# A change to a kernel

A Trainium2 kernel in raw Bass. Each change is traced through the code before it is run; then its result is given, and at the end why.

## The inputs

From the reference program:

~~~python
D_MODEL = 1024
BATCH = 1
SEQ = 1024
DEPTH = 1
DEC_BATCH = 8
DEC_SEQ = 1
PAST_LEN = 1024
PAGE_SIZE = 128
M_HEADS = 4
M_DQK = 64
M_DV = 128
M_CHUNK = 64
GATE_CAP = 15.0
N_HEADS = 8
N_KV = 2
HEAD_DIM = 64
HPG = N_HEADS // N_KV
CMP_BLOCK = 32
SEL_BLOCK = 64
TOP_K = 16
WINDOW = 512
Q_BLOCK = 128
ROPE_DIM = HEAD_DIM // 4
ROPE_THETA = 500000.0
D_FF = ((8 * D_MODEL // 3 + 255) // 256) * 256
EPS = 1e-6
NEG = -1e30
MQK = M_HEADS * M_DQK
MV = M_HEADS * M_DV
NQ = N_HEADS * HEAD_DIM
NKV = N_KV * HEAD_DIM
SPLITS = (('mq', MQK), ('mk', MQK), ('mv', MV), ('mo', MV), ('mi', M_HEADS), ('mf', M_HEADS),
          ('nq', NQ), ('nkv', 6 * NKV), ('ng', 3 * N_HEADS), ('ga', D_MODEL), ('gb', D_MODEL))
D_IN = sum(n for _, n in SPLITS)
kernel_name = 'hybrid_mlstm_nsa_decode_step'
~~~

The reference program's inputs, by name, type and shape:

~~~text
x_prompt: float32 [1, 1024, 1024]
x_sample: float32 [8, 1, 1024]
c_prompt: float32 [1, 1024]
c_sample: float32 [8, 1024]
cache_cmp_kv: float32 [1, 80, 128, 2, 2, 64]
cache_slc_kv: float32 [1, 80, 128, 2, 2, 64]
cache_win_kv: float32 [1, 8, 512, 2, 2, 64]
state_mlstm_C: float32 [1, 8, 4, 64, 128]
state_mlstm_n: float32 [1, 8, 4, 64]
state_mlstm_m: float32 [1, 8, 4]
page_table: int32 [8, 8]
g_pre_mix: float32 [1, 1024]
g_post_mix: float32 [1, 1024]
g_pre_ffn: float32 [1, 1024]
g_post_ffn: float32 [1, 1024]
w_ada: float32 [1, 1024, 6144]
b_ada: float32 [1, 6144]
w_in: float32 [1, 1024, 4896]
b_in: float32 [1, 4896]
mlstm_norm_w: float32 [1, 512]
w_cmp_k: float32 [1, 32, 64]
w_cmp_v: float32 [1, 32, 64]
w_proj_a: float32 [1, 512, 1024]
w_proj_b: float32 [1, 512, 1024]
w_out: float32 [1, 1024, 1024]
w_up: float32 [1, 1024, 5632]
w_down: float32 [1, 2816, 1024]
~~~

## The kernel

This version passes the check below. Parts that the changes do not touch are left out, as marked.

~~~python
from contextlib import ExitStack
import itertools
import numpy as np
import concourse.bass as bass
from concourse import mybir
ALU = mybir.AluOpType
ACT = mybir.ActivationFunctionType
AX = mybir.AxisListType
F32 = mybir.dt.float32
FR = mybir.dt.float32r
I32 = mybir.dt.int32
P = 128
D = 1024
KD = D // P
SEQ = 1024
NT = SEQ // P
NS = 8
TOK = SEQ + NS
TG = TOK // 3
MH, DQK, DV = 4, 64, 128
NH, NKV, HD = 8, 2, 64
HPG = NH // NKV
CAP = 15.0
CMP, SEL, WIN = 32, 64, 512
PAST, PAGE = 1024, 128
NPAGE = PAST // PAGE
NCMP = SEQ // CMP
# ... lines 28 to 31 left out
C_MQ, C_MK, C_MV, C_MO, C_MI, C_MF = 0, 256, 512, 1024, 1536, 1540
C_NQ, C_KV, C_NG, C_GA, C_GB, D_IN = 1544, 2056, 2824, 2848, 3872, 4896
MIX = C_GA
# ... lines 35 to 38 left out
NB = 45
# ... lines 40 to 73 left out
class Tally:
    def __init__(self, sem):
        self.sem, self.base, self.n, self.trip, self.per = sem, 0, 0, None, 0
# ... lines 77 to 79 left out
    def end(self, trips):
        assert self.n == self.per, f"{self.sem.name}: per trip {self.n}, not {self.per}"
# ... lines 82 to 86 left out
def build(nc, t, outs):
    (y_prompt, y_sample, cmp_prompt, slc_prompt, win_prompt, C_prompt, n_prompt, m_prompt,
     cmp_sample, slc_sample, win_sample, C_sample, n_sample, m_sample) = outs
    with ExitStack() as ctx:
        def sb(name, shape, dt=F32):
            return ctx.enter_context(nc.sbuf_tensor(name, shape, dt))
        def sem(name):
            return ctx.enter_context(nc.semaphore(name))
        ps = ctx.enter_context(nc.psum_tensor("ps", [P, 8, 512], F32))
        const = sb("const", [P, CONST.shape[1]])
        def cst(name, rows=P):
            return const[0:rows, CAT[name][0]:CAT[name][1]]
        ident = cst("ident")
# ... lines 100 to 107 left out
        ones = sb("ones", [P, P])
        mnormB = sb("mnormB", [P, MH * DV])
# ... lines 110 to 113 left out
        xn, hT, arena = (place[n] for n in ("xn_", "hT_", "arena_"))
# ... lines 115 to 140 left out
        Pm = room(0, NT, MIX)
        Ps = room(NT * MIX, MIX, rows=NS)
# ... lines 143 to 146 left out
        yaT = room(at, MH, TOK)
# ... lines 148 to 150 left out
        def take(rows, *shape):
            nonlocal at
            v = room(at, *shape, rows=rows)
            at += int(np.prod(shape))
            return v
        at = NT * MIX + 2 * MIX + 2 * KD * BW
        gate = take(P, 9, 8)
        gi, lf, gtmp = take(P, 36), take(P, 36), take(P, 36)
        iR, fR, bR, aR, AR, nmxR, eiR, emR, ainR = (take(32, P) for _ in range(9))
        row = sb("row", [1, 6, 32])
        colR = take(32, 4)
        tok = take(P, 4, 32)
        astB = take(P, 32)
        nmxM = xn[0:32, 1, 512:1024].rearrange("p (h t) -> p h t", h=MH)
        qk, vone, qe, ke = ([take(P, *shape) for _ in range(2)]
                            for shape in ((2 * MH, DQK), (MH, DV + 1), (MH, DQK), (MH, DQK)))
        qT, qeT, kT = ([take(DQK, MH, P), xn[0:DQK, j // 2, (j % 2) * 512:(j % 2 + 1) * 512].rearrange("p (h t) -> p h t", h=MH)]
                       for j in range(3))
        wexp, wgt = room(NT * MIX + MIX, MH, P), [room(NT * MIX + MIX + (j + 1) * MH * P, MH, P) for j in range(2)]
# ... lines 170 to 175 stand in the diff
        vc = take(2 * NCMP, NKV * HD)
        gts = take(P, NT, 3 * NH)
        pc = take(P, NT, 2, NCMP)
        nmx, rsum, rec = take(P, 4), take(P, 4), take(P, 4)
        nmxc, csum = take(P, 2, NT), take(P, NT, 2)
        at = at_nsa + 3520
        wck, wcv = take(P, HD), take(P, HD)
        at_free = at
        pbuf = [Pm[:, u, 0:SEQ] for u in range(3)]
        qT_ = [Pm[:, 3 + e, 0:SEQ] for e in range(2)]
        ptbuf = [Pm[:, 5 + u, 0:SEQ] for u in range(3)]
        pcT = [Pm[0:2 * NCMP, 2 + b, SEQ:SEQ + 512] for b in range(2)]
# ... lines 188 to 192 left out
        def span_of(k):
            i = k // 2
            lo = max(0, i - WIN // P) if k % 2 == 0 else 0
# ... lines 196 to 236 left out
        SR = NS * NH
# ... lines 238 to 253 left out
        hv = take(32, DV)
# ... lines 255 to 258 left out
        Scm, pcm = take(SR, NCMP), take(SR, NCMP)
        imp, msk, small = take(SR, 16), take(SR, 16), take(SR, 16)
        zrow = take(1, 64)
        sT_, sC = room(1800, DQ, DV), room(6 * TOK, DQ, DV)
        x1_dram = nc.dram_tensor("x1", [SEQ, D], F32, kind="Internal").ap()
# ... lines 264 to 301 left out
        s_const, s_vrow, s_x = (sem(n) for n in ("const_c", "vrow_bmix", "x"))
        s_ada = [sem(f"ada{s}") for s in range(3)]
        s_ada_used = sem("ada_used")
        s_cT, s_vT, s_cS = sem("cT_ps"), sem("vT_ps"), sem("cT_silu")
        s_modps, s_mod, s_ss, s_ms, s_sd = (
            sem(n) for n in ("mod_ps", "mod", "ss", "meansq", "std"))
        s_xn, s_xT, s_xT_act, s_xT_dve = (sem(n) for n in ("xn", "xT", "xT_act", "xT_dve"))
        s_sT, s_sh = sem("sampleT"), sem("sample_h")
        s_wmix = [sem(f"wmix{s}") for s in range(2)]
        s_mixps, s_mix = sem("mix_ps"), sem("mix")
        s_rope, s_rows = sem("rope"), sem("rows_out")
        s_gate, s_tanh, s_gabs, s_gln, s_gRps, s_gR, s_rowps, s_rowsb, s_colps, s_bR = (
            sem(n) for n in ("gate", "tanh", "gabs", "gln", "gR_ps", "gR", "row_ps", "row_sb", "col_ps", "bR"))
        s_gexp, s_tokps, s_tok = sem("gexp"), sem("tok_ps"), sem("tok")
        s_ones, s_stage, s_qkps, s_qTs, s_kTs, s_zps, s_arg, s_we, s_Sps, s_w, s_st, s_h, s_C = (
            sem(n) for n in ("ones", "stage", "qk_ps", "qT", "kT", "z_ps", "w_arg", "w_exp", "S_ps", "w", "state_ps", "h", "C"))
        s_kvps, s_kvT, s_wc, s_cw, s_cps, s_cT2, s_gts = (
            sem(n) for n in ("kv_ps", "kvT", "w_cmp", "cmp_weighted", "cmp_ps", "cmpT", "gates"))
        s_S, s_max, s_exp, s_rec, s_scaled, s_cscaled, s_pv, s_comb = (
            sem(n) for n in ("att_S", "att_max", "att_exp", "att_sum_inv", "att_scaled", "att_cmp_scaled", "att_pv", "att_O_taken"))
        s_pt, s_ev = [sem("pt_A"), sem("pt_B")], [sem("ev_A"), sem("ev_B")]
        s_yb = sem("ybT_sample")
        s_scr, s_scrg, s_smp, s_newwin = sem("scratch"), sem("scratch_gates"), sem("sample_in"), sem("new_win")
# ... lines 325 to 334 stand in the diff
            return s_mgps, 4 * (max(u for u, unit in enumerate(mg_units) if unit[2] == load) + 1)
        s_vld = [s_ldk[0], s_ldv[0], s_ldk[1], s_ldv[1]]
        def keys_landed(b):
# ... lines 338 to 340 left out
        s_rw = [sem(f"rows_w{j}") for j in range(4)]
        s_rhi, s_rlo, s_ra, s_rused = sem("rows_w_hi"), sem("rows_w_lo"), sem("rows_a"), sem("rows_used")
        s_yps, s_ytsq, s_ytdve, s_out, s_ss2 = (
            sem(n) for n in ("y_ps", "y_sq", "y_taken", "rows_ready", "ss_x1"))
        s_xr, s_stored = ([sem(f"{n}{j}") for j in range(3)] for n in ("x_tile", "rows_stored"))
# ... lines 346 to 352 stand in the diff
            g, k = divmod(step, KN[rnd])
            if k < KN[rnd] - 1:
                eng.wait_ge(s_rused, (0, 3 * (KN[0] - 1))[rnd] + g * (KN[rnd] - 1) + k + 1)
# ... lines 356 to 373 left out
        def take_T(eng, copy, t, bank):
            j, k, e = items[t]
            for b, blocks, turn in fills_T[t][0]:
# ... lines 377 to 379 left out
                if k is None:
                    if j:
                        eng.wait_ge(s_pv, pv_before(j - 1, 2 * NT - 2) + 1)
                    copy(pcT[b], ps[0:2 * NCMP, 4 + b, :]).then_inc(s_ev[b], 1)
# ... lines 384 to 389 left out
        s_modrow = sem("mod_row")
        s_hsplit, s_whi, s_wlo = sem("h_split"), sem("w_hi"), sem("w_lo")
        @block.sync
        def _(sp):
            sp.dma_start(ptab[:, :], t["page_table"].rearrange("b j -> (b j)").unsqueeze(0)).then_inc(s_const, 16)
            sp.dma_start(const[:, :], t["const"]).then_inc(s_const, 16)
            sp.dma_start(mnormB[:, :], t["mlstm_norm_w"].partition_broadcast(P)).then_inc(s_const, 16)
# ... lines 397 to 444 left out
            sp.wait_ge(s_rope, 3)
            for n, lo, w in (("q", C_MQ, 256), ("k", C_MK, 256), ("v", C_MV, 512), ("o", C_MO, 512), ("g", C_NG, 24)):
                sp.dma_start(scr[n], Ps[:, lo:lo + w]).then_inc(s_scr, 16)
            sp.dma_start(win_sample[0, :, 0:WIN - 1].rearrange("b r a g d -> b (r a g d)"),
                         t["cache_win_kv"][0, :, 1:WIN].rearrange("b r a g d -> b (r a g d)")).then_inc(s_newwin, 16)
            sp.wait_ge(s_ya, NT)
# ... lines 451 to 525 left out
            sp.wait_ge(s_pv, NH * NT)
# ... lines 527 to 535 left out
            sp.wait_ge(s_sCn, 1)
# ... lines 537 to 638 left out
        def _(pool):
            nc.gpsimd.memset(cT, 0.0)
            nc.gpsimd.memset(ones[:, :], 1.0).then_inc(s_ones, 1)
            pool.wait_ge(s_ones, 1)
            pool.wait_ge(s_mix, 4 + 36)
# ... lines 644 to 648 left out
            with pool.Fori(0, NT // 2) as i:
                for s in range(2):
                    pm = Pm[:, bass.ds(i * 2 + s, 1), :]
                    q3 = pm[:, :, 0:256].rearrange("p a (h d) -> p (a h) d", d=DQK)
                    k3 = pm[:, :, 256:512].rearrange("p a (h d) -> p (a h) d", d=DQK)
                    def per_head(j):
                        return tok[:, j, bass.ds(i * 2 * MH + s * MH, MH)].unsqueeze(2).to_broadcast([P, MH, DQK])
# ... lines 656 to 658 left out
                    nc.gpsimd.tensor_tensor(nmxM, nmxR.unsqueeze(1).to_broadcast([32, MH, P]),
                                            ident[0:32, bass.ds(i * 2 * MH + s * MH, MH)].unsqueeze(2).to_broadcast([32, MH, P]),
                                            ALU.mult).then_inc(s_stage, 1)
                    pool.wait_ge(s_st, i * 2 + (s + 1))
# ... lines 663 to 668 stand in the diff
                for g in range(NKV):
# ... lines 670 to 675 stand in the diff
                    continue
                kind, i, _, nb = span_of(k)
                u, col = unit_at(n), 3 * (2 * j + e) + 2 - kind
                pool.wait_ge(s_rec, u + 1)
                nc.gpsimd.tensor_scalar(pbuf[u % 3][:, 0:nb * P], pbuf[u % 3][:, 0:nb * P], rec[:, u % 4:u % 4 + 1],
                                        gts[:, i, col:col + 1], ALU.mult, ALU.mult).then_inc(s_scaled, 1)
            with pool.Fori(0, NS // 2) as i:
                for s in range(2):
                    pool.wait_ge(s_ldk[s], i * 272 + 272)
                    for a, w in ((0, wck), (1, wcv)):
# ... lines 686 to 692 stand in the diff
                src = (merT, aT)[rnd]
                n = 384 if g < 2 else 264
                cols = slice(g * 384, g * 384 + n)
                if rnd == 0 and g == 0:
# ... lines 697 to 707 left out
                nc.gpsimd.tensor_copy(ra_hi[rnd][step % 3][:, 0:n], src[:, k, cols]).then_inc(s_pool, 1)
                pool.wait_ge(s_pool, pools)
                nc.gpsimd.tensor_tensor(ra_lo[rnd][step % 3][:, 0:n], src[:, k, cols], ra_hi[rnd][step % 3][:, 0:n], ALU.subtract)\
                  .then_inc(s_ra, 1)
            def split_h(n):
# ... lines 713 to 720 left out
                nc.gpsimd.tensor_copy(h_hi[:, :, cols], raw).then_inc(s_pool, 1)
                pool.wait_ge(s_pool, pools)
                nc.gpsimd.tensor_tensor(h_lo[:, :, cols], raw, h_hi[:, :, cols], ALU.subtract).then_inc(s_hsplit, 1)
# ... lines 724 to 738 left out
        def _(act):
# ... lines 740 to 771 left out
            with act.Fori(0, NT // 2) as i:
                for s in range(2):
                    act.wait_ge(s_qkps, i * 4 + (2 * s + 1))
                    act.wait_ge(s_st, i * 2 + (s + 1))
                    nc.scalar.activation(qT[s], ps[0:DQK, 0, :].rearrange("p (h t) -> p h t", h=MH), ACT.Copy, scale=DQK ** -0.5)\
                      .then_inc(s_qTs, 1)
                    act.wait_ge(s_arg, i * 2 + (s + 2))
                    nc.scalar.activation(wexp, wexp, ACT.Exp).then_inc(s_we, 1)
                    act.wait_ge(s_qkps, i * 4 + (2 * s + 2))
# ... lines 781 to 792 stand in the diff
                    act.wait_ge(s_scrg, 32)
# ... lines 794 to 803 stand in the diff
                sp_ = ps[:, 2 * (t % 2):2 * (t % 2) + 2, :].rearrange("p b c -> p (b c)")
                if k is None:
                    if j:
                        for b in range(2):
                            act.wait_ge(s_pt[b], fills_T[t - PAIR][1][b])
                    nc.scalar.activation(pc.rearrange("p i e c -> p e i c"),
                                         sp_[:, 256:768].rearrange("p (e i c) -> p e i c", e=2, c=NCMP), ACT.Exp).then_inc(s_exp, 1)
# ... lines 811 to 835 left out
            def samples_act(n):
                if n == 0:
                    act.wait_ge(s_cg, 1)
                    for x in (sg, hg):
                        nc.scalar.activation(x[:, 4:7], x[:, 4:7], ACT.Exp)
                    nc.scalar.activation(hg[:, 7:8], hg[:, 7:8], ACT.Exp, scale=-1.0).then_inc(s_cge, 1)
                if n == 1:
                    nc.scalar.activation(hmo, hmo, ACT.Sigmoid)
                    nc.scalar.activation(sgt, sgt, ACT.Sigmoid).then_inc(s_shd, 1)
# ... lines 845 to 854 left out
                if n == 6:
                    act.wait_ge(s_sh2, 1)
                    nc.scalar.activation(hg[:, 9:10], hg[:, 9:10], ACT.Sqrt).then_inc(s_shd, 1)
                if n == 19:
                    for turn, x, j in ((1, Scm, 0), (2, Swn, 2)):
                        act.wait_ge(s_softm, turn)
                        nc.scalar.activation(x, x, ACT.Exp, bias=small[:, j:j + 1], accum_out=small[:, 4 + j:5 + j]).then_inc(s_softe, 1)
                if n == 22:
                    act.wait_ge(s_softm, 3)
                    nc.scalar.activation(Ssl, Ssl, ACT.Exp, bias=small[:, 1:2], accum_out=small[:, 5:6]).then_inc(s_softe, 1)
                if n == 24:
                    act.wait_ge(s_sPT, 1)
                    nc.scalar.activation(PTs[:, 0, :], ps[:, 4, :], ACT.Copy).then_inc(s_sPTe, 1)
# ... lines 868 to 974 left out
        def _(dve):
            own = Tally(s_dve)
            def step(ins):
                ins.then_inc(s_dve, 1)
                own.n += 1
                dve.wait_ge(s_dve, own.value())
# ... lines 981 to 999 left out
            nc.vector.tensor_scalar(rstd[:, :], ss[:, :], 1.0 / D, EPS, ALU.mult, ALU.add).then_inc(s_ms, 1)
# ... lines 1001 to 1018 left out
            dve.sem_inc(s_mod, 1)
# ... lines 1020 to 1029 left out
            nc.vector.tensor_tensor(hT[:, :, SEQ:TOK], hT[:, :, SEQ:TOK], modT[:, 0:8, 1:9], ALU.add).then_inc(s_sh, 1)
            dve.sem_inc(s_mix, 4)
            dve.wait_ge(s_vrow, 96 + 16)
            for u in range(36):
# ... lines 1034 to 1037 left out
                nc.vector.tensor_tensor(dst, ps[0:rows, n % 4 if n < NT else 4, 0:PA], bmix[0:rows, cols], ALU.add).then_inc(s_mix, 1)
# ... lines 1039 to 1047 left out
            dve.wait_ge(s_mix, 4 + 36)
            taken = itertools.count()
            def mix_take():
                v = next(taken)
                j, n = divmod(v, 9)
                w = B_HI[j] - B_LO[j]
                cols = slice(B_LO[j], B_HI[j])
                rows, dst = (P, Pm[:, n, cols]) if n < NT else (NS, Ps[:, cols])
                dve.wait_ge(s_mixps, 36 + v + 1)
                nc.vector.tensor_tensor(dst, ps[0:rows, 2 + 2 * (v % 2), 0:w], bmix[0:rows, cols], ALU.add).then_inc(s_mix, 1)
            def rope(rows, pm, lead, which):
                for lo, heads in which:
                    h8 = heads * 8
                    if lead:
                        v = pm[:, :, lo:lo + heads * HD].rearrange("p t (h d) -> p t h d", d=HD)
                        x1, x2 = v[:, :, :, 0:8], v[:, :, :, 8:16]
                        tmp = [xn[:, j // 2, (j % 2) * 512:(j % 2) * 512 + NT * h8].rearrange("p (t h d) -> p t h d", t=NT, d=8)
                               for j in range(4)]
                        co, si = (cst(c).rearrange("p (t d) -> p t d", t=NT).unsqueeze(2).to_broadcast([P, NT, heads, 8])
                                  for c in ("cos", "sin"))
                    else:
                        v = pm[:, lo:lo + heads * HD].rearrange("p (h d) -> p h d", d=HD)
                        x1, x2 = v[:, :, 0:8], v[:, :, 8:16]
                        tmp = [xn[0:NS, j // 2, (j % 2) * 512:(j % 2) * 512 + h8].rearrange("p (h d) -> p h d", d=8)
                               for j in range(4)]
                        co, si = (cst(c, NS).unsqueeze(1).to_broadcast([NS, heads, 8]) for c in ("scos", "ssin"))
                    nc.vector.tensor_tensor(tmp[0], x1, co, ALU.mult)
                    nc.vector.tensor_tensor(tmp[1], x2, si, ALU.mult)
                    nc.vector.tensor_tensor(tmp[2], x2, co, ALU.mult)
                    step(nc.vector.tensor_tensor(tmp[3], x1, si, ALU.mult))
                    nc.vector.tensor_tensor(x1, tmp[0], tmp[1], ALU.subtract)
                    step(nc.vector.tensor_tensor(x2, tmp[2], tmp[3], ALU.add))
            KV_HEADS = ((C_KV, NKV), (C_KV + 256, NKV), (C_KV + 512, NKV))
            step(nc.vector.memset(gate, 0.0))
            step(nc.vector.tensor_copy(gate[:, 0:NT, :], Pm[:, :, C_MI:C_MI + 8]))
            nc.vector.tensor_copy(gate[0:NS, NT, :], Ps[:, C_MI:C_MI + 8]).then_inc(s_gate, 1)
# ... lines 1084 to 1091 left out
            nc.vector.scalar_tensor_tensor(lf, lf, 0.0, gtmp, ALU.min, ALU.subtract).then_inc(s_gate, 1)
# ... lines 1093 to 1100 left out
            dve.sem_inc(s_gR, 1)
# ... lines 1102 to 1110 left out
            nc.vector.tensor_tensor(row[:, 5, :], row[:, 3, :], row[:, 4, :], ALU.subtract).then_inc(s_rowsb, 1)
# ... lines 1112 to 1116 left out
            nc.vector.tensor_tensor(emR, bR, nmxR, ALU.subtract).then_inc(s_bR, 1)
# ... lines 1118 to 1123 left out
            for x in (s_C, s_h, s_arg, s_w):
                dve.sem_inc(x, 1)
# ... lines 1126 to 1137 left out
            def m_weights(c, s):
                dve.wait_ge(s_we, c + 1)
                dve.wait_ge(s_Sps, c + 1)
                nc.vector.tensor_tensor(wgt[s], wexp, ps[:, 3, :].rearrange("p (h t) -> p h t", h=MH), ALU.mult).then_inc(s_w, 1)
            def m_back(c):
                dve.wait_ge(s_st, c + 3)
                num = ps[:, 5:7, 0:2 * (DV + 1)].rearrange("p b (j e) -> p b j e", e=DV + 1)
                step(nc.vector.tensor_copy(dn.rearrange("p (b j) -> p b j", b=2), num[:, :, :, DV]))
                for h in range(MH):
                    src = ps[0:DQK, 7, h * (DV + 1):(h + 1) * (DV + 1)] if h < 3 else ps[0:DQK, 6, 2 * (DV + 1):3 * (DV + 1)]
                    ins = nc.vector.scalar_tensor_tensor(Cst[:, h, :], Cst[:, h, :], astB[0:DQK, bass.ds(c * MH + h, 1)],
                                                         src, ALU.mult, ALU.add)
                ins.then_inc(s_C, 1)
                step(nc.vector.scalar_tensor_tensor(dn, dn, -1.0, dn, ALU.mult, ALU.max))
                step(nc.vector.tensor_tensor(dn, dn, tok[:, 2, bass.ds(c * MH, MH)], ALU.max))
                step(nc.vector.reciprocal(dn, dn))
                pm = Pm[:, bass.ds(c, 1), 512:1024].rearrange("p a (b j v) -> p (a b) j v", b=2, v=DV)
                for b in range(2):
# ... lines 1156 to 1161 stand in the diff
            mix_take()
            for c in range(NT - 1):
                m_front(c + 1, (c + 1) % 2)
                mix_take()
                m_back(c)
                mix_take()
# ... lines 1168 to 1210 stand in the diff
                j, k, e = items[t]
                dve.wait_ge(s_S, t + 1)
                sp_ = ps[:, 2 * (t % 2):2 * (t % 2) + 2, :].rearrange("p b c -> p (b c)")
                if k is None:
                    c3 = sp_[:, 256:768].rearrange("p (e x) -> p e x", e=2)
                    step(nc.vector.tensor_tensor(c3, c3, cst("cmp_add").unsqueeze(1).to_broadcast([P, 2, NT * NCMP]), ALU.add))
                    c4 = sp_[:, 256:768].rearrange("p (x c) -> p x c", c=NCMP)
                    flat = nmxc.rearrange("p e i -> p (e i)")
                    step(nc.vector.tensor_reduce(flat, c4, AX.X, ALU.max, negate=True))
                    nc.vector.tensor_tensor(c4, c4, flat.unsqueeze(2).to_broadcast([P, 2 * NT, NCMP]), ALU.add).then_inc(s_max, 1)
                    return
                kind, i, lo, nb = span_of(k)
# ... lines 1223 to 1229 left out
                nc.vector.tensor_reduce(nmx[:, u % 4:u % 4 + 1], sp_[:, a:z], AX.X, ALU.max, negate=True).then_inc(s_max, 1)
            def cmp_scale(t):
# ... lines 1232 to 1239 left out
                nc.vector.tensor_tensor(p3, p3, flat.unsqueeze(2).to_broadcast([P, 2 * NT, NCMP]), ALU.mult).then_inc(s_cscaled, 1)
# ... lines 1241 to 1261 left out
            def samples_dve(n):
                if n == 0:
                    dve.wait_ge(s_smp, 16 * 33)
                    for x in (sg, hg):
                        step(nc.vector.tensor_tensor(x[:, 6:7], x[:, 1:2], x[:, 2:3], ALU.add))
                        step(nc.vector.tensor_tensor(x[:, 3:4], x[:, 6:7], x[:, 0:1], ALU.max))
                        nc.vector.tensor_tensor(x[:, 4:5], x[:, 0:1], x[:, 3:4], ALU.subtract)
                        step(nc.vector.tensor_tensor(x[:, 5:6], x[:, 6:7], x[:, 3:4], ALU.subtract))
                        step(nc.vector.memset(x[:, 6:8], 0.0))
                    nc.vector.tensor_copy(hg[:, 7:8], hg[:, 3:4]).then_inc(s_cg, 1)
# ... lines 1272 to 1278 stand in the diff
                                                HD ** -0.5, None, ALU.mult)
                    step(nc.vector.tensor_copy(knT, ps[:, 5, 64:80].rearrange("p (a b) -> p a b", a=2)))
                    dve.sem_inc(s_Qall, 1)
                if n == 2:
                    dve.wait_ge(s_wc, 144)
                    step(nc.vector.tensor_tensor(sT_, sC, sq.unsqueeze(2).to_broadcast([P, DQ, DV]), ALU.mult))
                    nc.vector.tensor_reduce(sW[:, 0:DV], sT_.rearrange("p a v -> p v a"), AX.X, ALU.add)
                    step(nc.vector.tensor_tensor(hsum[:, 0, :], sq, sk, ALU.mult))
                    step(nc.vector.tensor_tensor(hsum[:, 1, :], sq, sn, ALU.mult))
                    nc.vector.tensor_reduce(sW[:, DV:DV + 2], hsum, AX.X, ALU.add).then_inc(s_sWd, 1)
                if n == 3:
                    dve.wait_ge(s_sWp, 1)
# ... lines 1291 to 1304 left out
                if n == 4:
                    dve.wait_ge(s_cge, 1)
                    dve.wait_ge(s_sWd, 1)
# ... lines 1308 to 1312 left out
                    dve.sem_inc(s_sCn, 1)
                if n == 6:
# ... lines 1315 to 1317 left out
                    step(nc.vector.scalar_tensor_tensor(hg[:, 8:9], hs[:, DV + 1:DV + 2], hg[:, 5:6], hg[:, 8:9], ALU.mult, ALU.add))
# ... lines 1319 to 1321 left out
                    step(nc.vector.tensor_scalar(hv, hv, hg[:, 8:9], None, ALU.mult))
                    step(nc.vector.tensor_tensor(hsq, hv, hv, ALU.mult))
                    step(nc.vector.tensor_reduce(hg[:, 9:10], hsq, AX.X, ALU.add))
                    nc.vector.tensor_scalar(hg[:, 9:10], hg[:, 9:10], 1.0 / DV, EPS, ALU.mult, ALU.add).then_inc(s_sh2, 1)
                if n == 8:
                    dve.wait_ge(s_shd, 2)
                    step(nc.vector.reciprocal(hg[:, 9:10], hg[:, 9:10]))
                    step(nc.vector.tensor_scalar(hv, hv, hg[:, 9:10], None, ALU.mult))
# ... lines 1330 to 1336 stand in the diff
                    nc.vector.tensor_copy(Scm, ps[0:SR, 3, 64:64 + NCMP])
                    step(nc.vector.tensor_copy(Swn[:, 0:WIN], ps[0:SR, 2, :]))
                    nc.vector.tensor_tensor(Swn[:, WIN:], ps[0:SR, 3, 8:16], cst("own_new", SR), ALU.add)
                    nc.vector.tensor_tensor(Ssl[:, PAST:], ps[0:SR, 3, 0:8], cst("own_new", SR), ALU.add)
                    step(nc.vector.memset(Swn[:, 0:1], NEG))
                    nc.vector.tensor_reduce(small[:, 0:1], Scm, AX.X, ALU.max, negate=True).then_inc(s_softm, 1)
                    nc.vector.tensor_reduce(small[:, 2:3], Swn, AX.X, ALU.max, negate=True).then_inc(s_softm, 1)
                    step(nc.vector.memset(zrow, 0.0))
                if n == 20:
                    dve.wait_ge(s_softe, 1)
# ... lines 1347 to 1353 stand in the diff
                                                        ALU.is_equal, ALU.mult))
                    step(nc.vector.tensor_reduce(small[:, 10:11], imp[:, 1:16], AX.X, ALU.max))
                    step(nc.vector.tensor_scalar(msk, cst("blk", SR), small[:, 10:11], NEG, ALU.is_equal, ALU.mult))
                    for j in range(2):
                        ins = nc.vector.tensor_tensor(Ssl[:, j * 512:(j + 1) * 512].rearrange("p (k c) -> p k c", c=SEL),
                                                      ps[0:SR, j, :].rearrange("p (k c) -> p k c", c=SEL),
                                                      msk[:, j * 8:(j + 1) * 8].unsqueeze(2).to_broadcast([SR, 8, SEL]), ALU.add)
                    step(ins)
                    nc.vector.tensor_reduce(small[:, 1:2], Ssl, AX.X, ALU.max, negate=True).then_inc(s_softm, 1)
                if n == 23:
                    dve.wait_ge(s_softe, 3)
# ... lines 1365 to 1369 left out
                    dve.sem_inc(s_soft, 1)
                if n == 24:
                    dve.wait_ge(s_sPT, 1)
                    nc.vector.tensor_copy(PTw[:, 0:256], ps[:, 5, 0:256])
# ... lines 1374 to 1380 stand in the diff
                                                    ps[g * HD:(g + 1) * HD, 0, h:SR:NH])
                    ins.then_inc(s_yb, 1)
            def rows_lo(rnd, step):
                dve.wait_ge(s_rhi, (0, 3 * KD)[rnd] + step + 1)
                nc.vector.tensor_tensor(rw_lo[rnd][step % RW[rnd]][:, :], rw_raw[rnd][step % RW[rnd]],
                                        rw_hi[rnd][step % RW[rnd]][:, :], ALU.subtract).then_inc(s_rlo, 1)
            samples_dve(0)
            for u, (m, q, load) in enumerate(mg_units):
# ... lines 1389 to 1394 left out
                nc.vector.tensor_tensor(merT[:, m, q * TG:(q + 1) * TG], sgm[0], sgm[1], ALU.add).then_inc(s_mgdve, 1)
# ... lines 1396 to 1402 left out
            def G_copy(rnd, samples):
# ... lines 1404 to 1409 left out
                dve.sem_inc(s_Gsb, 1)
# ... lines 1411 to 1416 left out
            def mean_sq(g):
                nc.vector.tensor_scalar(rstd[:, 3 * g:3 * g + 3], ss[:, 3 * g:3 * g + 3], 1.0 / D, EPS, ALU.mult, ALU.add).then_inc(s_ms, 1)
# ... lines 1419 to 1478 left out
            def w_lo(place, count):
                dve.wait_ge(s_whi, count)
                nc.vector.tensor_tensor(wup_lo[place][:, :, :], wup[place], wup_hi[place][:, :, :], ALU.subtract).then_inc(s_wlo, 1)
# ... lines 1482 to 1496 left out
            nc.vector.tensor_tensor(h_lo[:, :, 7 * P:8 * P], hraw[1], h_hi[:, :, 7 * P:8 * P], ALU.subtract).then_inc(s_hsplit, 1)
            dve.wait_ge(s_sT, 2)
            step(nc.vector.tensor_tensor(hraw_s, ps[:, 6, 0:64].rearrange("p (k c) -> p k c", c=NS), sc2[:, :, 1:9], ALU.mult))
            nc.vector.tensor_tensor(hraw_s, hraw_s, modT[:, 24:32, 1:9], ALU.add).then_inc(s_sh, 1)
            dve.sem_inc(s_updve, 2)
# ... lines 1502 to 1545 left out
        def _(pe):
# ... lines 1547 to 1551 left out
            nc.tensor.transpose(ps[:, 6, 0:96], vrows, ident[0:96, 0:96]).then_inc(s_vT, 1)
# ... lines 1553 to 1593 left out
            for u in range(36):
# ... lines 1595 to 1597 left out
                pe.wait_ge(s_mix, u + 1)
# ... lines 1599 to 1608 left out
            def mix_unit():
# ... lines 1610 to 1614 left out
                pe.wait_ge(s_mix, 4 + 36 + v - 1)
# ... lines 1616 to 1624 left out
            nc.tensor.transpose(ps[0:32, 5, P:2 * P], lf[:, 0:32], ident).then_inc(s_gRps, 1)
# ... lines 1626 to 1628 left out
            nc.tensor.transpose(ps[0:1, 5, 32:64], bR[:, P - 1:P], ident[0:32, 0:32]).then_inc(s_rowps, 1)
# ... lines 1630 to 1632 left out
            nc.tensor.transpose(ps[0:32, 6, 1:2], row[:, 4, :], ident[0:1, 0:1]).then_inc(s_colps, 1)
# ... lines 1634 to 1637 left out
            nc.tensor.matmul(ps[:, 5, P:P + 32], ones[0:1, :], row[:, 5, :], start=True, stop=True).then_inc(s_tokps, 1)
# ... lines 1639 to 1641 left out
            pe.sem_inc(s_st, 2)
            pe.sem_inc(s_zps, 1)
# ... lines 1644 to 1665 left out
            def m_back(c, s):
# ... lines 1667 to 1669 left out
                pe.wait_ge(s_h, c + 1)
# ... lines 1671 to 1678 left out
                ins.then_inc(s_st, 1)
# ... lines 1680 to 1694 left out
            def keys_T(j):
                lo = C_KV + (256, 512)[j // 2]
# ... lines 1697 to 1701 left out
            pe.wait_ge(s_rope, 1)
            pe.wait_ge(s_h, NT + 1)
# ... lines 1704 to 1711 left out
            for tile in range(NT):
                nc.tensor.matmul(ps[:, 7, 4 * tile:4 * tile + 4], kcw[:, tile, :], cst("block")[:, 28:32],
                                 start=True, stop=True)
            for tile in range(NT):
                ins = nc.tensor.matmul(ps[0:NCMP, 7, 64:64 + NKV * HD], cst("block")[:, 28 - 4 * tile:60 - 4 * tile],
# ... lines 1717 to 1738 stand in the diff
                    if turn:
                        pe.wait_ge(s_ev[b], turn)
                    for x in range(4):
                        ins = nc.tensor.transpose(ps[:, 4 + b, x * P:(x + 1) * P], Pm[:, 4 * b + x, lo:lo + P], ident)
                    ins.then_inc(s_pt[b], 1)
            def att_S(t):
# ... lines 1745 to 1756 left out
                kind, i, lo, nb = span_of(k)
# ... lines 1758 to 1779 left out
            def att_PV(t):
                j, k, _ = items[t]
                kind, i, lo, nb = span_of(k)
# ... lines 1783 to 1808 left out
                    att_S(n + 2)
                if n and items[n - 1][2] == 1:
                    att_PV(n - 1)
# ... lines 1812 to 1823 stand in the diff
                        nc.tensor.matmul(ps[0:SR, 3, j * NS:(j + 1) * NS], Qall.rearrange("p b h -> p (b h)"), knT[:, j, :],
                                         start=True, stop=True)
                    pe.wait_ge(s_sWd, 1)
                    nc.tensor.matmul(ps[0:32, 3, 288:288 + DV + 2], cst("quarter"), sW, start=True, stop=True).then_inc(s_sWp, 1)
                if 5 <= n <= 19 and n % 2:
                    scores(n // 2 - 2)
                if 3 <= n <= 18 and n % 2:
                    b = (n - 3) // 2
                    pe.wait_ge(*keys_landed(b))
                    if n == 11:
                        pe.wait_ge(s_sya, 1)
                    for j in range(NPAGE):
                        ins = nc.tensor.transpose(ps[:, 4 + j // 4, (j % 4) * P:(j % 4 + 1) * P], pg_slc[b % 2][:, j, :], ident)
                    ins.then_inc(s_pgps, 1)
                if 3 <= n <= 18 and n % 2 == 0:
                    b, s = (n - 4) // 2, (n - 4) // 2 % 2
                    pe.wait_ge(s_pga, 2 * b + 1)
                    for j in range(WIN // P):
                        nc.tensor.transpose(ps[:, 4, j * P:(j + 1) * P], pg_win[s][:, j, :], ident)
                    pe.wait_ge(s_cmul, b + 1)
# ... lines 1844 to 1850 stand in the diff
                    for j in range(NPAGE):
                        ins = nc.tensor.matmul(ps[0:NCMP, 5, 64:64 + P], cst("block")[:, 28 - 4 * j:60 - 4 * j],
                                               pg_cmp[s][:, j, P:2 * P], start=(j == 0), stop=(j == NPAGE - 1))
# ... lines 1854 to 1860 stand in the diff
                        nc.tensor.transpose(ps[:, 4, j * SR:(j + 1) * SR], Ssl[:, j * P:(j + 1) * P], ident[0:SR, 0:SR])
                    for j in range(WIN // P):
                        nc.tensor.transpose(ps[:, 5, j * SR:(j + 1) * SR], Swn[:, j * P:(j + 1) * P], ident[0:SR, 0:SR])
                    nc.tensor.transpose(ps[0:NCMP, 5, 256:320], Scm, ident[0:SR, 0:SR])
                    nc.tensor.transpose(ps[0:NS, 5, 320:384], Ssl[:, PAST:], ident[0:SR, 0:SR])
                    nc.tensor.transpose(ps[0:NS, 5, 384:448], Swn[:, WIN:], ident[0:SR, 0:SR]).then_inc(s_sPT, 1)
                if n == 25:
                    pe.wait_ge(s_sPTe, 2)
                    O = ps[:, 0, 0:SR]
                    nc.tensor.matmul(O, Ps[:, C_KV + 384:C_KV + 512], PTw[0:NS, 320:384], start=True, stop=False)
                    nc.tensor.matmul(O, Ps[:, C_KV + 640:C_KV + 768], PTw[0:NS, 384:448], start=False, stop=False)
                    for b in range(NS):
                        nc.tensor.matmul(ps[:, 0, b * NH:(b + 1) * NH], vcs[:, b, :], PTw[0:NCMP, 256 + b * NH:256 + (b + 1) * NH],
                                         start=False, stop=False, skip_group_check=True)
                if 25 <= n <= 32:
                    b, v = n - 25, (n - 25) % 4
                    pe.wait_ge(*values_landed(b))
                    out = ps[:, 0, b * NH:(b + 1) * NH]
                    for j in range(NPAGE):
                        nc.tensor.matmul(out, pv_slc[v][:, j, :], PTs[:, 0, j * SR + b * NH:j * SR + (b + 1) * NH],
                                         start=False, stop=False, skip_group_check=True)
                    for j in range(WIN // P):
                        ins = nc.tensor.matmul(out, pv_win[v][:, j, :], PTw[:, j * SR + b * NH:j * SR + (b + 1) * NH],
# ... lines 1884 to 1890 stand in the diff
                pe.wait_ge(s_pgd, 2 * b + 2)
                Q2 = Qpad.rearrange("p b h -> p (b h)")
                for j in range(2):
                    nc.tensor.matmul(ps[0:SR, j, :], Q2, pT[:, j * 512:(j + 1) * 512], start=first, stop=last)
                nc.tensor.matmul(ps[0:SR, 2, :], Q2, wT, start=first, stop=last)
                nc.tensor.matmul(ps[0:SR, 3, 64:64 + NCMP], Q2, ckT, start=first, stop=last).then_inc(s_free, 1)
                if last:
                    pe.wait_ge(s_free, NS)
                    pe.sem_inc(s_soft, 1)
# ... lines 1900 to 1905 left out
            pe.wait_ge(s_comb, NH // 2 * NT)
            for u, (m, q, load) in enumerate(mg_units):
# ... lines 1908 to 1915 left out
                if u == 16:
                    pe.wait_ge(s_yb, 1)
                    pe.wait_ge(s_sya, 1)
# ... lines 1919 to 2001 left out
            pe.sem_inc(s_upused, 1)
            def up_pe(i, s):
# ... lines 2004 to 2009 left out
                pe.sem_inc(s_upused, 1)
# ... lines 2011 to 2043 left out
~~~

## The check

Each version is built for the chip and then run in the instruction-level simulator with its race detector on. The run must end, and the outputs must be finite and agree with the reference within bounds. A version can fail by a data race, a semaphore race, a deadlock, NaN or inf, wrong values, a read of memory that it has not written, or a refusal by the build. The simulator fills memory that was never written with NaN and refuses most reads of bytes that still belong to an earlier tile.

## Change 1, to the kernel above

~~~diff
--- before.py
+++ after.py
@@ -170,6 +170,8 @@
         Cst = sb("Cst", [DQK, MH, DV + 1])
         dn = take(P, MH)
         hn = take(P, 32)
+        hsq2 = take(P, 2, DV)
+        rtmp = [hsq2[0:NS, j // 2, (j % 2) * 64:(j % 2 + 1) * 64] for j in range(4)]
         at = at_nsa
         kdup = [[ybT[:, 2, 0:SEQ], take(P, SEQ)], [ybT[:, 3, 0:SEQ], take(P, SEQ)]]
         kcdup = take(P, NKV, NCMP)
@@ -325,10 +327,11 @@
         s_ldk, s_ldv = [sem("pages_k0"), sem("pages_k1")], [sem("pages_v0"), sem("pages_v1")]
         s_free, s_cmul, s_pgps, s_pga, s_pgd, s_qp = (
             sem(n) for n in ("pages_used", "pages_weighted", "pages_T", "pages_act", "pages_dve", "q_padded"))
-        s_Qps, s_Qall, s_soft, s_softm, s_softe, s_impps, s_sPT, s_sPTe, s_Osum = (
-            sem(n) for n in ("Q_ps", "Q_all", "soft", "soft_max", "soft_exp", "imp_ps", "sPT_ps", "sPT", "sample_O"))
-        s_cg, s_cge, s_sWd, s_sWp, s_sh2, s_shd, s_sCn, s_syT, s_sya = (
-            sem(n) for n in ("sm_gate", "sm_exp", "sm_W", "sm_W_ps", "sm_h", "sm_std", "sm_C", "sm_yT", "sm_ya"))
+        s_sps, s_Qall, s_soft, s_softm, s_softe, s_sPT, s_sPTe = (
+            sem(n) for n in ("samples_ps", "Q_all", "soft", "soft_max", "soft_exp", "sPT_ps", "sPT"))
+        s_cg, s_cge, s_sWd, s_sWp, s_sh2, s_shd, s_sCn, s_sya = (
+            sem(n) for n in ("sm_gate", "sm_exp", "sm_W", "sm_W_ps", "sm_h", "sm_std", "sm_C", "sm_ya"))
+        SP_Q, SP_Y, SP_IMP, SP_O = 1, 2, 3, 4
         s_wmg, s_wl = ([sem(f"{n}{j}") for j in range(2)] for n in ("wmerge", "w_up"))
         s_mgps, s_mgact, s_mgmul, s_mgdve = (sem(n) for n in ("merge_ps", "merge_sig", "merge_mul", "merge_dve"))
         def mg_done(load):
@@ -346,7 +349,7 @@
         s_diag, s_Gps, s_Gsb = sem("diag"), sem("G_ps"), sem("G_sb")
         s_xn2, s_hT, s_hTa, s_hTd = sem("xn_ffn"), sem("hT_ps"), sem("hT_act"), sem("hT_dve")
         s_upps, s_upact, s_updve, s_upused = sem("up_ps"), sem("up_act"), sem("up_dve"), sem("up_used")
-        s_mo, s_y, s_yT, s_ya, s_ya2, s_hsd = sem("mo_sig"), sem("y"), sem("yT_ps"), sem("yaT"), sem("yaT_act"), sem("h_std")
+        s_mo, s_mon, s_y, s_yT, s_ya, s_hsd = sem("mo_sig"), sem("mo_norm"), sem("y"), sem("yT_ps"), sem("yaT"), sem("h_std")
         s_dve, s_act, s_pool = sem("dve_steps"), sem("act_steps"), sem("pool_steps")
         KVB, YTB = (0, 1, 3, 5), (6, 7, 2, 4)
         def freed(eng, rnd, step):
@@ -663,6 +666,9 @@
                     nc.gpsimd.tensor_tensor(ke[s], k3, per_head(3), ALU.mult)
                     nc.gpsimd.tensor_copy(vone[s][:, :, 0:DV], pm[:, :, 512:1024].rearrange("p a (h v) -> p (a h) v", v=DV))\
                       .then_inc(s_stage, 1)
+            for c in range(NT):
+                pool.wait_ge(s_mo, c + 1)
+                nc.gpsimd.tensor_tensor(Pm[:, c, C_MO:C_MO + 512], Pm[:, c, C_MO:C_MO + 512], mnormB[:, :], ALU.mult).then_inc(s_mon, 1)
             pool.wait_ge(s_wc, 128)
             pool.wait_ge(s_rope, 1)
             for src, w, lo in ((kcw, wck, C_KV), (vcw, wcv, C_KV + 128)):
@@ -670,6 +676,25 @@
                     ins = nc.gpsimd.tensor_tensor(src[:, :, g * HD:(g + 1) * HD], Pm[:, :, lo + g * HD:lo + (g + 1) * HD],
                                                   w.unsqueeze(1).to_broadcast([P, NT, HD]), ALU.mult)
             ins.then_inc(s_cw, 1)
+            pools = 0
+            def pool_step(ins):
+                nonlocal pools
+                ins.then_inc(s_pool, 1)
+                pools += 1
+                pool.wait_ge(s_pool, pools)
+            pool.wait_ge(s_rope, 2)
+            for lo, heads in ((C_NQ, NH), (C_KV, NKV), (C_KV + 256, NKV), (C_KV + 512, NKV)):
+                v = Ps[:, lo:lo + heads * HD].rearrange("p (h d) -> p h d", d=HD)
+                x1, x2 = v[:, :, 0:8], v[:, :, 8:16]
+                tmp = [x[:, 0:heads * 8].rearrange("p (h d) -> p h d", d=8) for x in rtmp]
+                co, si = (cst(c, NS).unsqueeze(1).to_broadcast([NS, heads, 8]) for c in ("scos", "ssin"))
+                nc.gpsimd.tensor_tensor(tmp[0], x1, co, ALU.mult)
+                nc.gpsimd.tensor_tensor(tmp[1], x2, si, ALU.mult)
+                nc.gpsimd.tensor_tensor(tmp[2], x2, co, ALU.mult)
+                pool_step(nc.gpsimd.tensor_tensor(tmp[3], x1, si, ALU.mult))
+                nc.gpsimd.tensor_tensor(x1, tmp[0], tmp[1], ALU.subtract)
+                pool_step(nc.gpsimd.tensor_tensor(x2, tmp[2], tmp[3], ALU.add))
+            pool.sem_inc(s_rope, 1)
             pool.wait_ge(s_gts, 1)
             for n, (j, k, e) in enumerate(items):
                 if k is None:
@@ -686,7 +711,6 @@
                         v = pg_cmp[s][:, :, a * NKV * HD:(a + 1) * NKV * HD].rearrange("p j (g d) -> p j g d", g=NKV)
                         ins = nc.gpsimd.tensor_tensor(v, v, w.unsqueeze(1).unsqueeze(1).to_broadcast([P, NPAGE, NKV, HD]), ALU.mult)
                     ins.then_inc(s_cmul, 1)
-            pools = 0
             def split_a(rnd, step):
                 nonlocal pools
                 g, k = divmod(step, KN[rnd])
@@ -781,12 +805,11 @@
                     nc.scalar.activation(qeT[s], ps[0:DQK, 0, :].rearrange("p (h t) -> p h t", h=MH), ACT.Copy, scale=DQK ** -0.5)\
                       .then_inc(s_qTs, 1)
             for c in range(NT):
-                ins = nc.scalar.activation(Pm[:, c, C_MO:C_MO + 512], Pm[:, c, C_MO:C_MO + 512], ACT.Sigmoid)
-            ins.then_inc(s_mo, 1)
+                nc.scalar.activation(Pm[:, c, C_MO:C_MO + 512], Pm[:, c, C_MO:C_MO + 512], ACT.Sigmoid).then_inc(s_mo, 1)
+            act.wait_ge(s_st, NT + 2)
+            nc.scalar.activation(gts, Pm[:, :, C_NG:C_NG + 24], ACT.Sigmoid).then_inc(s_gts, 1)
             act.wait_ge(s_h, NT + 2)
             nc.scalar.activation(hn, hn, ACT.Sqrt).then_inc(s_hsd, 1)
-            act.wait_ge(s_st, NT + 2)
-            nc.scalar.activation(gts, Pm[:, :, C_NG:C_NG + 24], ACT.Sigmoid).then_inc(s_gts, 1)
             for j in range(4):
                 act.wait_ge(s_kvps, j + 1)
                 if j == 0:
@@ -794,10 +817,10 @@
                 ins = key_rows(nc.scalar.copy, j, range(NKV) if j % 2 else (1,))
                 ins.then_inc(s_kvT, 1)
             act.wait_ge(s_mix, 4 + 36 + NB)
-            for c in range(1, NT, 2):
+            for c in range(NT):
                 act.wait_ge(s_yT, c + 1)
                 nc.scalar.activation(yaT[:, :, c * P:(c + 1) * P], ps[:, YTB[c % 4], :].rearrange("p (h t) -> p h t", h=MH), ACT.Copy)\
-                  .then_inc(s_ya2, 1)
+                  .then_inc(s_ya, 1)
             def att_exp(t):
                 j, k, e = items[t]
                 act.wait_ge(s_max, t + 1)
@@ -1156,6 +1179,12 @@
                     ins = nc.vector.tensor_tensor(pm[:, b, :, :], num[:, b, :, 0:DV],
                                                   dn[:, 2 * b:2 * b + 2].unsqueeze(2).to_broadcast([P, 2, DV]), ALU.mult)
                 ins.then_inc(s_h, 1)
+            H4 = Pm[:, :, 512:1024].rearrange("p t (h v) -> p t h v", v=DV)
+            def h_sq(c):
+                dve.wait_ge(s_h, c + 2)
+                for j in range(2):
+                    step(nc.vector.tensor_tensor(hsq2, H4[:, c, 2 * j:2 * j + 2], H4[:, c, 2 * j:2 * j + 2], ALU.mult))
+                    step(nc.vector.tensor_reduce(hn[:, c * MH + 2 * j:c * MH + 2 * j + 2], hsq2, AX.X, ALU.add))
             m_front(0, 0)
             mix_take()
             m_weights(0, 0)
@@ -1168,43 +1197,37 @@
                 mix_take()
                 m_weights(c + 1, (c + 1) % 2)
                 mix_take()
+                h_sq(c)
             m_back(NT - 1)
-            dve.wait_ge(s_h, NT + 1)
-            H4 = Pm[:, :, 512:1024].rearrange("p t (h v) -> p t h v", v=DV)
-            for c in range(NT):
-                step(nc.vector.tensor_tensor(wexp, H4[:, c], H4[:, c], ALU.mult))
-                step(nc.vector.tensor_reduce(hn[:, c * MH:(c + 1) * MH], wexp, AX.X, ALU.add))
-                if c % 2:
-                    mix_take()
+            h_sq(NT - 1)
             nc.vector.tensor_scalar(hn, hn, 1.0 / DV, EPS, ALU.mult, ALU.add).then_inc(s_h, 1)
+            mix_take()
+            mix_take()
             rope(P, Pm, [NT], KV_HEADS)
             dve.sem_inc(s_rope, 1)
+            mix_take()
             dve.wait_ge(s_hsd, 1)
             step(nc.vector.reciprocal(hn, hn))
-            dve.wait_ge(s_mo, 1)
             for c in range(NT):
-                sl = H4[:, c]
-                step(nc.vector.tensor_tensor(sl, sl, hn[:, c * MH:(c + 1) * MH].unsqueeze(2).to_broadcast([P, MH, DV]), ALU.mult))
-                step(nc.vector.tensor_tensor(Pm[:, c, 512:1024], Pm[:, c, 512:1024], mnormB[:, :], ALU.mult))
-                nc.vector.tensor_tensor(Pm[:, c, 512:1024], Pm[:, c, 512:1024], Pm[:, c, C_MO:C_MO + 512], ALU.mult).then_inc(s_y, 1)
-                if c % 2:
+                dve.wait_ge(s_mon, c + 1)
+                for h in range(MH):
+                    ins = nc.vector.scalar_tensor_tensor(H4[:, c, h], H4[:, c, h], hn[:, c * MH + h:c * MH + h + 1],
+                                                         Pm[:, c, C_MO + h * DV:C_MO + (h + 1) * DV], ALU.mult, ALU.mult)
+                ins.then_inc(s_y, 1)
+                if c in (1, 3, 5, 7):
                     mix_take()
                 if c in (3, 5):
                     dve.wait_ge(s_kvps, c - 2)
                     dve.wait_ge(s_scrg, 32)
                     key_rows(nc.vector.tensor_copy, c - 3, (0,)).then_inc(s_kvT, 1)
-            rope(P, Pm, [NT], ((C_NQ, NH),))
-            dve.sem_inc(s_rope, 1)
             dve.wait_ge(s_cps, 1)
             for half in range(2):
                 for g in range(NKV):
                     nc.vector.tensor_copy(kcdup[half * HD:(half + 1) * HD, g, :], ps[g * HD:(g + 1) * HD, 7, 0:NCMP])
                 ins = nc.vector.tensor_copy(vc[half * NCMP:(half + 1) * NCMP, :], ps[0:NCMP, 7, 64:64 + NKV * HD])
             ins.then_inc(s_cT2, 2)
-            for c in range(0, NT, 2):
-                dve.wait_ge(s_yT, c + 1)
-                nc.vector.tensor_copy(yaT[:, :, c * P:(c + 1) * P], ps[:, YTB[c % 4], :].rearrange("p (h t) -> p h t", h=MH)).then_inc(s_ya, 2)
-            rope(NS, Ps, [], ((C_NQ, NH),) + KV_HEADS)
+            mix_take()
+            rope(P, Pm, [NT], ((C_NQ, NH),))
             dve.sem_inc(s_rope, 1)
             dve.wait_ge(s_gts, 1)
             def att_max(t):
@@ -1272,7 +1295,7 @@
                     step(nc.vector.tensor_scalar(sq, sq, DQK ** -0.5, None, ALU.mult))
                     step(nc.vector.memset(Qall, 0.0))
                 if n == 1:
-                    dve.wait_ge(s_Qps, 1)
+                    dve.wait_ge(s_sps, SP_Q)
                     for g in range(NKV):
                         nc.vector.tensor_scalar(Qall[g * HD:(g + 1) * HD, :, g * HPG:(g + 1) * HPG].rearrange("p b h -> p h b"),
                                                 ps[0:HD, 5, g * HPG * NS:(g + 1) * HPG * NS].rearrange("p (h b) -> p h b", b=NS),
@@ -1330,7 +1353,7 @@
                     step(nc.vector.tensor_tensor(hv, hv, hw, ALU.mult))
                     nc.vector.tensor_tensor(hv, hv, hmo, ALU.mult).then_inc(s_sh2, 1)
                 if n == 10:
-                    dve.wait_ge(s_syT, 1)
+                    dve.wait_ge(s_sps, SP_Y)
                     nc.vector.tensor_copy(yaT[:, :, SEQ:TOK], ps[:, 5, 256:288].rearrange("p (b h) -> p h b", h=MH)).then_inc(s_sya, 1)
                 if n == 19:
                     dve.wait_ge(s_soft, 1)
@@ -1347,7 +1370,7 @@
                     step(nc.vector.reciprocal(small[:, 8:9], small[:, 4:5]))
                     nc.vector.tensor_scalar(pcm, Scm, small[:, 8:9], None, ALU.mult).then_inc(s_soft, 1)
                 if n == 22:
-                    dve.wait_ge(s_impps, 1)
+                    dve.wait_ge(s_sps, SP_IMP)
                     step(nc.vector.tensor_reduce(imp, ps[0:SR, 4, 0:NCMP].rearrange("p (k r) -> p k r", r=2), AX.X, ALU.add))
                     step(nc.vector.tensor_reduce(small[:, 9:10], imp[:, 1:16], AX.X, ALU.min))
                     step(nc.vector.scalar_tensor_tensor(imp[:, 1:16], imp[:, 1:16], small[:, 9:10], cst("blk", SR)[:, 1:16],
@@ -1374,7 +1397,7 @@
                     nc.vector.tensor_copy(PTw[0:NCMP, 256:320], ps[0:NCMP, 5, 256:320])
                     nc.vector.tensor_copy(PTw[0:NS, 320:448], ps[0:NS, 5, 320:448]).then_inc(s_sPTe, 1)
                 if n == 32:
-                    dve.wait_ge(s_Osum, 1)
+                    dve.wait_ge(s_sps, SP_O)
                     for h in range(NH):
                         g, odd = h // HPG, h % 2
                         ins = nc.vector.tensor_copy(ybT[odd * HD:(odd + 1) * HD, h // 2, SEQ:TOK],
@@ -1717,22 +1740,19 @@
                                        vcw[:, tile, :], start=(tile == 0), stop=(tile == NT - 1))
             ins.then_inc(s_cps, 1)
             mix_unit()
+            pe.wait_ge(s_cT2, 2)
             pe.wait_ge(s_mix, 4 + 36 + NB)
             for c in range(NT):
                 pe.wait_ge(s_y, c + 1)
-                if c == 1:
-                    pe.wait_ge(s_cT2, 2)
                 if c >= 4:
-                    pe.wait_ge(*((s_ya2, (c - 4) // 2 + 1) if c % 2 else (s_ya, c - 2)))
+                    pe.wait_ge(s_ya, c - 3)
                 for h in range(MH):
                     ins = nc.tensor.transpose(ps[:, YTB[c % 4], h * P:(h + 1) * P], Pm[:, c, 512 + h * DV:512 + (h + 1) * DV], ident)
                 ins.then_inc(s_yT, 1)
             pe.wait_ge(s_kvT, 6)
             pe.wait_ge(s_ya, NT)
-            pe.wait_ge(s_ya2, NT // 2)
-            pe.wait_ge(s_cT2, 2)
             pe.wait_ge(s_gts, 1)
-            pe.wait_ge(s_rope, 3)
+            pe.wait_ge(s_rope, 2)
             def att_q(j):
                 lo = C_NQ + 2 * j * HD
                 for b, turn in fills_Q[j]:
@@ -1812,12 +1832,13 @@
             att_PV(NI - 1)
             def samples_pe(n):
                 if n == 1:
+                    pe.wait_ge(s_rope, 3)
                     for h in range(NH):
                         nc.tensor.transpose(ps[0:HD, 5, h * NS:(h + 1) * NS], Ps[:, C_NQ + h * HD:C_NQ + (h + 1) * HD], ident[0:NS, 0:NS])
                     for j in range(2):
                         lo = C_KV + 256 * (j + 1)
                         ins = nc.tensor.transpose(ps[:, 5, 64 + j * NS:64 + (j + 1) * NS], Ps[:, lo:lo + P], ident[0:NS, 0:NS])
-                    ins.then_inc(s_Qps, 1)
+                    ins.then_inc(s_sps, 1)
                 if n == 3:
                     pe.wait_ge(s_Qall, 1)
                     for j in range(2):
@@ -1844,7 +1865,7 @@
                     pe.wait_ge(s_pgd, 2 * b + 1)
                     if n == 10:
                         pe.wait_ge(s_sh2, 2)
-                        nc.tensor.transpose(ps[:, 5, 256:288], hv, ident[0:32, 0:32]).then_inc(s_syT, 1)
+                        nc.tensor.transpose(ps[:, 5, 256:288], hv, ident[0:32, 0:32]).then_inc(s_sps, 1)
                     for j in range(NPAGE):
                         nc.tensor.matmul(ps[:, 5, 4 * j:4 * j + 4], pg_cmp[s][:, j, 0:P], cst("block")[:, 28:32],
                                          start=True, stop=True)
@@ -1854,7 +1875,7 @@
                     ins.then_inc(s_pgps, 1)
                 if n == 22:
                     pe.wait_ge(s_soft, 2)
-                    nc.tensor.matmul(ps[0:SR, 4, 0:NCMP], cst("same_group", SR), pcm, start=True, stop=True).then_inc(s_impps, 1)
+                    nc.tensor.matmul(ps[0:SR, 4, 0:NCMP], cst("same_group", SR), pcm, start=True, stop=True).then_inc(s_sps, 1)
                 if n == 24:
                     pe.wait_ge(s_soft, 3)
                     for j in range(NPAGE):
@@ -1884,7 +1905,7 @@
                                                start=False, stop=False, skip_group_check=True)
                     ins.then_inc(s_free, 1)
                 if n == 32:
-                    nc.tensor.matmul(ps[:, 0, 0:SR], ones[0:1, :], zrow[:, 0:SR], start=False, stop=True).then_inc(s_Osum, 1)
+                    nc.tensor.matmul(ps[:, 0, 0:SR], ones[0:1, :], zrow[:, 0:SR], start=False, stop=True).then_inc(s_sps, 1)
             def scores(b):
                 first, last = b == 0, b == NS - 1
                 pe.wait_ge(s_pga, 2 * b + 2)
~~~

### Trace

1. The hunks in order.
- Hunk 1 adds `hsq2 = take(P, 2, DV)` and four `rtmp` views on partitions 0-7.
- Hunk 2 merges `s_Qps`, `s_syT`, `s_impps` and `s_Osum` into `s_sps`, with values 1 to 4.
- Hunk 3 adds `s_mon` and drops `s_ya2`.
- Hunk 4 has Pool multiply the `C_MO` columns by `mnormB`.
- Hunk 5 has Pool rotate `Ps`. Hunk 6 moves `pools = 0` up.
- Hunk 7: ACT increments `s_mo` per tile, and `gts` goes ahead of the `hn` square root. Hunk 8: ACT takes all eight `yaT` tiles.
- Hunks 9 and 10 add `h_sq`, reshape the y loop, move `mix_take` calls, and drop the DVE `yaT` copies and the DVE rotation of `Ps`.
- The remaining hunks rename waits, and PE gets the new `s_cT2`, `s_ya` and `s_rope` waits.

2. Count of `mix_take`. Printed old calls: 2 before the loop, 4 in each of 7 trips, then 4 and 4, giving 38. The remaining 7 of `NB = 45` sit in left-out lines. New calls: 30, then 2, 1, 4 and 1, again 38. The total still reaches 45.

3. Does the KV rope now run before its columns exist? `v = 9*j + n`. Old: 41 takes precede it, which excludes tiles 5 to 7 of piece 4, so the passing KV columns must lie in pieces 0 to 3, complete at 36 takes. New: 37 + 2 = 39 takes precede it. The NQ rope follows all 45. Both are covered.

4. Does the earlier `gts` read see unfinished columns `C_NG`? Its old gate `s_h >= 10` implied 41 takes, so by the same arithmetic those columns lie in pieces 0 to 3. The new gate is `s_st >= 10`, the last PE back step. That step needs weights from `m_weights(7)`, before which 7 + 2 + 24 + 3 = 36 takes were issued. Piece 3 ends at v = 35, so the count just suffices. PE's wait on `s_w` is in left-out lines, as it is for the passing use of `wgt`.

5. Do `gts` bytes overlap something DVE still uses after `s_st = 10`, such as `dn`, `tok` or `hsq2`? `at_nsa` and `BW` are left out. From the start of the mLSTM takes, `hn` ends at word 6148 and `hsq2` occupies 6148 to 6404. `gts` is at `at_nsa + 2240`. `hn` was live while `gts` was written before, so they are disjoint. For `hsq2` the overlap cannot be decided from the print. It stays as a residual risk, also toward buffers loaded before `s_rope` reaches 3.

6. `h_sq(c)`: `s_h` starts at 1, so `m_back(c)` brings it to c+2. The wait asks c+2: 2 for c=0, 5 for c=3, 9 for c=7. Each square is `[P,2,128]`, reduced into `hn` columns 4c+2j and 4c+2j+1, so all 32 are written. `step` waits between square, reduce and reuse, satisfying the Trainium skill's VectorE warning that DRAIN does not make same-engine reads safe.

7. The gate product. ACT writes tile c, `s_mo` = c+1, Pool waits c+1, multiplies and increments `s_mon`, and DVE waits c+1. Tile 0, tile 4 and tile 7 chain alike. `mnormB` arrives under `s_const`; Pool's earlier `s_mix >= 40` follows DVE work that comes after PE's const wait, in lines left out. The value is h · rstd · (sigmoid · weight), the old product regrouped. All Pool operands are in SBUF. The scalar `hn[:, c*MH+h]` is `[P,1]`, after a stepped reciprocal.

8. Rotation of `Ps` on Pool. `s_rope >= 2` comes after every `h_sq` and every take. Temporaries need at most 8·8 = 64 columns, exactly each `rtmp` view. Each product group ends in `pool_step` before its reader, and the final step waits before `pool.sem_inc(s_rope, 1)`. The cores are not mutually ordered, but partitions 0-7 belong to one core. `s_pool` reaches 8 and `split_a` carries on with the same `pools`.

9. Can two engines incrementing `s_rope` confuse a wait? DVE gives 1 and 2; Pool gives 3 only after seeing 2. Every value has one producer point. PE's attention waits for 2, and `samples_pe(1)` plus the sync engine wait for 3.

10. Is there a cycle? DVE's y loop needs `s_mon`, which needs only ACT and the finished Pool loop. DVE then waits `s_cps`, needing `s_cw`, issued by Pool before its wait for rope 2. PE issues unit 44 after `s_cps`, needing 43 takes; DVE has made 37 + 2 + 1 + 4 = 44. DVE sets `s_cT2` and takes v = 44, then PE passes both waits. At c=3, DVE has 42 takes before the `s_kvps` wait, enough for unit 43, which asks 42. No cycle appears.

11. `yaT` and its banks: `YTB` repeats every four tiles. Tile 4 waits `s_ya >= 1`, tile 7 waits 4, matching in-order ACT evacuation. Bank 7 is cleared by `s_cT2`, banks 2 and 4 by `s_mix >= 85`. `s_ya` ends at 8, the value sync waits for. Sync already waited for rope 3, so its loads still follow the DVE ropes.

12. `s_sps`: PE increments at n = 1, 10, 22 and 32, in the order of the constants 1 to 4, and DVE waits for exactly those. PE is the only producer and matmuls complete in program order, as the Trainium skill's TensorE page states, so no wait passes early.

13. Weighing: counts, producers and bank reuse close. The riskiest new access is the hoisted `gts` activation; it is closed for its columns by the 36 takes before `m_weights(7)` and for buffers PE reads by `act.wait_ge(s_st, NT + 2)`. The placement of `hsq2` is the only open point, in unprinted layout. The forecast is a pass.

Verdict before the run: it passes the check (chance of passing: 73 in 100).

### Result

The version failed with a data race.

~~~text
RaceCondition: Single-core race (core 0)
READ(arena) without proper synchronization with prior op WRITE(arena) which is DVE instruction #397, but this READ is only synchronized with DVE instructions through #386.
Prior Instruction I-5833 : DVE TensorTensor wait:S[mix_ps]>=80 out=[dt.float32@arena_set+21480:[[39150, 128], [1, 260]]] in=[dt.float32@ps_set+2048:[[4096, 128], [1, 260]], dt.float32@arena_set+27176:[[39150, 128], [1, 260]]] op=AluOpType.add  update:S[mix]++1
Current Instruction I-5843 : DVE TensorTensor out=[dt.float32@xn_set:[[2048, 128], [1, 512]]] in=[dt.float32@arena_set+1544:[[39150, 128], [2848, 8], [64, 8], [1, 8]], dt.float32@const_set+1084:[[1428, 128], [8, 8], [0, 8], [1, 8]]] op=AluOpType.mult 
~~~

## Trying a fix

The read is the first product of the NQ rope: offset 1544 is `C_NQ`, over 8 tiles and 8 heads. The write is a take: `mix_ps` >= 80 is `36 + v + 1`, so v = 43, tile 7 of piece 4, and 7*2848 + 1544 = 21480. By step 2's counts, `mix_take` at c = 7 issues v = 43. No `step` follows it, and the moved `mix_take()` for v = 44 signals `s_mix` without a DVE wait. Issue order alone does not order the read. Before the change v = 43 came at c = 5, with steps in between. DVE must wait for its own takes; `s_mix` = 4 + 36 + `NB` covers both and fits directly before this rope. The KV rope is clear: takes 37 and 38 write columns 1544 to 1804, below `C_KV`.

~~~diff
--- before.py
+++ after.py
@@ -1228,4 +1228,5 @@
             ins.then_inc(s_cT2, 2)
             mix_take()
+            dve.wait_ge(s_mix, 4 + 36 + NB)
             rope(P, Pm, [NT], ((C_NQ, NH),))
             dve.sem_inc(s_rope, 1)
~~~

All 45 takes are issued before the new wait, so `s_mix` reaches 85 without help from a later DVE instruction; the last needs only PE's unit 44, which asks 43 takes. The wait orders every piece 4 write before the rope, and adds no deadlock or space. What remains is a fault hidden behind this one, chiefly the unprinted placement of `hsq2` and `rtmp` against buffers filled while Pool rotates `Ps`. That leaves a pass likely, not certain. Chance of passing: 80 in 100.

The patched version passed the check.

The run confirms that the message's race is gone and that no fault shows behind it, `hsq2` and `rtmp` included; it was not run on a chip. The wait cures the fault. It also waits for take 44 in `Ps`, which this rope does not read; `4 + 36 + 44` would cover take 43. Take 44 is not "without a DVE wait": `mix_take` waits on `s_mixps`, though not for its own write.

## Why change 1 failed

The deciding rule, from the message and the Trainium skill's VectorE page, is that program order does not order a same-engine read after a write. In the passing kernel the `step` waits of tiles 6 and 7 covered take 43. That page measured stale data only without an intervening DVE op. Six copies and take 44 intervene here, so a chip would likely be unharmed; not run.

The trace in hindsight. Step 3 failed: "The NQ rope follows all 45. Both are covered." It counted takes issued before the rope and treated them as complete. Step 6 had itself cited the warning that DRAIN does not make same-engine reads safe, but applied it only to `h_sq`.

The printed diff removes both `step(...)` calls per tile from the y loop and leaves a bare `.then_inc(s_y, 1)`. No step listed the ordering that went with them. Writing out the waits between take 43 and the rope shows `s_cps` and `s_mixps` only, and PE's `4 + 36 + v - 1` stops one take short.

Step 10 used these same counts for deadlock but never for completion. Step 13 therefore named the wrong riskiest access: `gts` instead of the query rope. It also called the placement of `hsq2` "the only open point", while the completion of take 43 was open too; the patched version passed with that placement unchanged. Step 10's totals of 37 + 2 + 1 + 4 = 44 takes before the last one stand.

To carry over. When a change removes self-waiting steps from a VectorE loop or moves a write past them, find for each later VectorE read the semaphore wait that proves the last write of those bytes complete. An issue count is not that proof.
